# A change to a kernel

A Trainium2 kernel in raw Bass. Each change is traced through the code before it is run; then its result is given, and at the end why.

## The inputs

From the reference program:

~~~python
D_MODEL = 2048
BATCH = 1
SEQ = 256
DEPTH = 2
GRID_W = 64
CTX_LEN = 256
N_MIXERS = 2
N_LRU = (DEPTH + 1) // 2
N_ATT = DEPTH // 2
LRU_WIDTH = D_MODEL
LRU_BLOCKS = 16
LRU_BLOCK = LRU_WIDTH // LRU_BLOCKS
LRU_C = 8.0
CONV_W = 4
CONV_PAD = (2, 1)
ATT_HEAD_DIM = 64
ATT_HEADS = D_MODEL // (2 * ATT_HEAD_DIM)
ATT_V_DIM = 2 * ATT_HEAD_DIM
ATT_WIDTH = ATT_HEADS * ATT_V_DIM
ROPE_FREQS = ATT_HEAD_DIM // 4
ROPE_BASE = 10000.0
Q_BLOCK = 128
EPS = 1e-6
D_MIX = D_MODEL
SGU_WIDTH = D_MIX // 2
SGU_GROUPS = 8
SGU_GROUP_DIM = SGU_WIDTH // SGU_GROUPS
CHUNK = 128
ATTN_WIDTH = D_MIX - SGU_WIDTH
HEAD_DIM = 128
N_Q_HEADS = ATTN_WIDTH // HEAD_DIM
N_KV_HEADS = 2
KV_WIDTH = N_KV_HEADS * HEAD_DIM
ROPE_THETA = 10000.0
SPLIT_POINTS = (
    SGU_WIDTH,
    2 * SGU_WIDTH,
    3 * SGU_WIDTH,
    3 * SGU_WIDTH + ATTN_WIDTH,
    3 * SGU_WIDTH + ATTN_WIDTH + KV_WIDTH,
    3 * SGU_WIDTH + ATTN_WIDTH + 2 * KV_WIDTH,
)
KV_START = SPLIT_POINTS[3]
def setup_inputs(seed=0):
    out = dict(first_inputs(seed))
    for name, value in second_inputs(seed + 1).items():
        if name != "x":
            out[name + "_2"] = value
    return out
def setup_inputs(seed=0):
    import zlib
    import numpy as np
    out = dict(_drawn_inputs(seed))
    spreads = {}
    factors = {'lru_conv_b': 2.991,
     'lru_gate_b': 8.0,
     'att_q_norm': 8.0,
     'att_k_norm': 8.0,
     'att_lambda': 8.0,
     'att_subln': 5.278,
     'ctx_2': 6.038,
     'norm_w_2': 8.0,
     'b_mod_2': 7.638,
     'b_sgu_2': 8.0,
     'v_norm_w_2': 8.0,
     'q_norm_w_2': 8.0,
     'k_norm_w_2': 8.0}
    for name, (base, spread) in spreads.items():
        noise = np.random.default_rng([zlib.crc32(name.encode()), seed]).standard_normal(out[name].shape)
        drawn = base * np.exp(spread * noise) if base else spread * noise
        out[name] = __import__('jax').numpy.asarray(drawn.astype(out[name].dtype))
    for name, factor in factors.items():
        out[name] = (out[name] * factor).astype(out[name].dtype)
    return out
~~~

## The kernel

This version passes the check below. Parts that the changes do not touch are left out, as marked.

~~~python
from contextlib import ExitStack
import math
import numpy as np
import concourse.bass as bass
from concourse import mybir
F32 = mybir.dt.float32
F32R = mybir.dt.float32r
ALU = mybir.AluOpType
ACT = mybir.ActivationFunctionType
AX_X = mybir.AxisListType.X
P = 128
D = 2048
KT = D // P
T = 256
NT = 2 * T
TT = T // P
EPS = 1e-6
HALF = KT // 2
BLOCKS = 16
HEADS1 = 16
HD1 = 64
LAM_INIT = 0.8 - 0.6 * math.exp(-0.3)
GROUPS = 8
HEADS2 = 8
KV2 = 2
REP2 = HEADS2 // KV2
SCALE2 = float(P) ** -0.5
S_LRU = 0
S_LRU_OUT = S_LRU + 2 * BLOCKS
S_ATT = S_LRU_OUT + KT
S_ATT_OUT = S_ATT + 4 * HEADS1
S_NET2 = S_ATT_OUT + KT
L2_KV = 3 * GROUPS
L2_ATT = L2_KV + 2 * KV2
L2_OUT = L2_ATT + 2 * HEADS2
L2_STRIPS = L2_OUT + KT
N_STRIPS = S_NET2 + 2 * L2_STRIPS
MOD_FIRST = 8
SHIFT, SCALE, GATE = [0, 64, 112, 160], [16, 48, 96, 144], [32, 80, 128, 176]
U_OUT0 = 5 * (BLOCKS // 2)
U_ATT = U_OUT0 + KT
U_SGU = U_ATT + 4 * HEADS1
N_UNITS = U_SGU + 5 * GROUPS
F_OUT0 = 2 * BLOCKS
F_ATT = F_OUT0 + KT
F_SGU = F_ATT + 4 * (HEADS1 - 2)
C_LRU = MOD_FIRST
C_OUT0 = C_LRU + BLOCKS
C_ATT = C_OUT0 + KT
C_SGU = C_ATT + HEADS1
C_ALL = C_SGU + GROUPS
POOL_HALVES = (0, 1)
DVE_HALVES = tuple(h for h in range(2) if h not in POOL_HALVES)
_widths = dict(c=4 * KT, norm_g=4 * KT, conv_w=4 * BLOCKS, conv_b=BLOCKS, gate_b=4 * BLOCKS,
               lam=2 * BLOCKS, v_norm=2 * GROUPS, qk2=4, qk1=2, subln=1, att_lam=4)
TAB1, TAB2 = 2 * P + 2 * T, P + 2 * T
COL, _at = {}, 0
for _n, _w in _widths.items():
    COL[_n] = (_at, _at + _w)
    _at += _w
N_COLS = _at
def build(nc, ins, out):
    with ExitStack() as ctx:
        def sb(name, shape, dt=F32):
            return ctx.enter_context(nc.sbuf_tensor(name, shape, dt))
        def sems(phase, names):
            return {n: ctx.enter_context(nc.semaphore(phase + n)) for n in names.split()}
        xl = sb("xl", [P, KT, T])
        y = sb("y", [P, 2, KT, T])
        h_hi = sb("h_hi", [P, KT, NT], F32R)
        h_lo = sb("h_lo", [P, KT, NT], F32R)
        raw = sb("raw", [P, 4, HALF * P])
        w_hi = sb("w_hi", [P, 2, 2, HALF * P], F32R)
        w_lo = sb("w_lo", [P, 2, 2, HALF * P], F32R)
        cb = sb("cb", [P, 2, D])
        mod = sb("mod", [P, 192, 2])
        cols = sb("cols", [P, N_COLS])
        consts = sb("consts", [P, 2 * P + 2 + TAB1])
        small = sb("small", [P, 232])
        mw = sb("mw", [P, 2, D // 2])
        WORK = 4096
        work = sb("work", [P, WORK])
        psum = ctx.enter_context(nc.psum_tensor("psum", [P, 8, 512], F32))
        ident, ones = consts[:, 0:P], consts[:, P:2 * P]
        sel = consts[:, 2 * P:2 * P + 2]
        tab = consts[:, 2 * P + 2:2 * P + 2 + TAB1]
        ones64, rot1 = tab[:, 0:P], tab[:, P:2 * P]
        cos1, sin1 = (tab[:, 2 * P + n * T:2 * P + (n + 1) * T] for n in range(2))
        rot2 = tab[:, 0:P]
        cos2, sin2 = (tab[:, P + n * T:P + (n + 1) * T] for n in range(2))
        cond = mw[:, 0, 0:KT * 32].rearrange("p (k v) -> p k v", v=32)
        modrow = mw[:, 0, KT * 32:KT * 32 + 512]
        def col(name, a, n=1):
            return cols[:, bass.ds(COL[name][0] + a, n)]
        class Space:
            def __init__(self, *parts):
                self.parts = [[p, n, 0] for p, n in parts]
            def __call__(self, n):
                for part in self.parts:
                    if part[2] + n <= part[1]:
                        part[2] += n
                        return part[0][:, part[2] - n:part[2]]
                raise ValueError("work space")
        work_all = (work, WORK)
        xl_all = (xl[:, :, :].rearrange("p k t -> p (k t)"), KT * T)
        yc_all = (y[:, 1, :, :].rearrange("p k t -> p (k t)"), KT * T)
        cb_all = (cb[:, :, :].rearrange("p s k -> p (s k)"), 2 * D)
        def two(ap):
            return ap.rearrange("p (s t) -> p s t", s=2)
        _small_at = [0]
        def tiny(n):
            _small_at[0] += n
            assert _small_at[0] <= 232
            return small[:, _small_at[0] - n:_small_at[0]]
        neg_sp4, sp4 = tiny(2 * BLOCKS), tiny(2 * BLOCKS)
        half_gb = tiny(4 * BLOCKS)
        qg1, subg, lam_col = tiny(1), tiny(1), tiny(1)
        mod_a = tiny(2 * KT).rearrange("p (k s) -> p k s", s=2)
        eps_col, warm = tiny(1), tiny(1)
        rcol = tiny(NT // P)
        macc = tiny(5 * 4).rearrange("p (u s h) -> p u s h", s=2, h=2)
        S = sems(
            "", "consts_in cols_in x_in ctx2_in raw_in0 raw_in1 raw_in2 raw_in3 split_hi split_lo0 split_lo1 strip_done "
            "first_in0 first_in1 first_in2 first_in3 mw_in0 mw_in1 cb_in cb_tanh cb_ready mod_used junk_done macc_sum modrow_ready modcol_ps mod_cols "
            "pads_zero cond_tanh cond_ready start_dve start_act start_pe start_tab "
            "xa_done rcol_done rstd_ps mod_a_done xn_done sq_done sq_added ss_done sd_done rstd_done t_done hf_done hhi_done h_ready "
            "y_hi y_ready res_in0 res_in1 x_new out_stored "
        )
        raw_in = [S["raw_in0"], S["raw_in1"], S["raw_in2"], S["raw_in3"]]
        first_in = [S[f"first_in{q}"] for q in range(4)]
        mw_in = [S["mw_in0"], S["mw_in1"]]
        split_lo_done = [S["split_lo0"], S["split_lo1"]]
        res_in = [S["res_in0"], S["res_in1"]]
        L = sems("lru_", "gw_in0 gw_in1 u_evac conv_step xc_ready tg_done silu_done gate_done gates_tanh coef_step "
                 "coef_done m_done sqrt_done bx_done b_done scan_done ysum_done lru_y")
        gw_in = [L["gw_in0"], L["gw_in1"]]
        A = sems("att_", "k_evac q_evac v_evac tg sgl ssk ssq sso sdk sdq sdo rsk rsq rso kn qn rotk rotq kt1 kr qt1 qr "
                 "scores smax negmax expd rsum p1s attn attn_t attn_sb v_t v_sb av o_evac on att_y")
        G = sems("sgu_", "tab_in0 tab_in1 gu gv tz sz v_t sqv ssv sdv rsv vn s sb1 sb2 gu_y")
        B = sems("gqa_", "k_evac v_evac ssk sdk rsk kn rotk kt1 kr v_t v_sb "
                 "q_evac tz sz ssq sdq rsq qn rotq qt1 qr scores smax negmax expd rsum attn attn_t attn_sb av y2")
        def ge(eng, sem, value):
            if not (isinstance(value, int) and value <= 0):
                eng.wait_ge(sem, value)
        class Chain:
            def __init__(self, eng, sem, done, per):
                self.eng, self.sem, self.done, self.per, self.n = eng, sem, done, per, 0
            def __call__(self, ins):
                self.n += 1
                ins.then_inc(self.sem, 1)
                self.eng.wait_ge(self.sem, self.done + self.n)
            def close(self):
                assert self.n == self.per, (self.n, self.per)
        class Strip:
            def __init__(self, base, c, j=0, per=2):
                assert base % 2 == 0 and per % 2 == 0
                self.pair, self.par = (base + c) // 2 + (per // 2) * j, c % 2
                self.s = 2 * self.pair + self.par
        def load_strip(sp, pair, par, first=False):
            s = 2 * pair + par
            for half in range(2):
                if not first:
                    sp.wait_ge(split_lo_done[half], s - 1)
                sp.dma_start(raw[:, 2 * par + half, :], ins["weights"][2 * s + half]).then_inc(raw_in[2 * par + half], 16)
        def split_hi(act, pair, par, halves=(0, 1)):
            s = 2 * pair + par
            for half in halves:
                act.wait_ge(raw_in[2 * par + half], 16 * (pair + 1))
                if half == 0:
                    ge(act, S["strip_done"], s - 1)
                act.activation(w_hi[:, par, half, :], raw[:, 2 * par + half, :], ACT.Copy).then_inc(S["split_hi"], 1)
        def split_lo(eng, pair, par, halves=(0, 1)):
            s = 2 * pair + par
            for n, half in enumerate(halves):
                eng.wait_ge(S["split_hi"], 2 * s + half + 1)
                if n == 0:
                    ge(eng, S["strip_done"], s - 1)
                eng.tensor_tensor(w_lo[:, par, half, :], raw[:, 2 * par + half, :],
                                  w_hi[:, par, half, :].bitcast(F32), ALU.subtract).then_inc(split_lo_done[half], 1)
        def split_lo_pool(pool, pair, par):
            split_lo(pool, pair, par, POOL_HALVES)
        def split_lo_dve(dve, pair, par):
            split_lo(dve, pair, par, DVE_HALVES)
        def take_over(eng, s):
            for half in POOL_HALVES:
                eng.wait_ge(split_lo_done[half], s)
        def next_strip(split, eng, st):
            if not (isinstance(st.pair, int) and 2 * st.pair + st.par + 2 >= N_STRIPS):
                split(eng, st.pair + 1, st.par)
        def strip(pe, st, dst, n, operand=None):
            for half in range(2):
                pe.wait_ge(split_lo_done[half], st.s + 1)
                for kk in range(HALF):
                    k = half * HALF + kk
                    if operand is not None:
                        pe.wait_ge(operand[0], operand[1] + k + 1)
                    hi, lo = (w[:, st.par, half, kk * P:(kk + 1) * P] for w in (w_hi, w_lo))
                    pe.matmul(dst, hi, h_hi[:, k, 0:n], start=(k == 0), stop=False)
                    pe.matmul(dst, hi, h_lo[:, k, 0:n], start=False, stop=False)
                    mm = pe.matmul(dst, lo, h_hi[:, k, 0:n], start=False, stop=(k == KT - 1))
                if half == 1:
                    mm.then_inc(S["strip_done"], 1)
        pmod = psum[:, 7, :]
        def mod_products(pe, bank, chunk, q):
            for j in range(4):
                mm = pe.matmul(bank[32 * j:32 * j + 32, :], cond[:, 4 * q + j, :], chunk[:, j, :],
                               start=(q == 0), stop=(q == 3))
            mm.then_inc(S["mod_used"], 1)
        def mod_rows(act, m, bank):
            act.wait_ge(S["mod_used"], 4 * m + 4)
            ge(act, S["modcol_ps"], m)
            act.activation(modrow, bank, ACT.Copy).then_inc(S["modrow_ready"], 1)
        def mod_turn(pe, m, bank):
            pe.wait_ge(S["modrow_ready"], m + 1)
            for b in range(4):
                mm = pe.matmul(bank[:, 2 * b:2 * b + 2], modrow[:, b * P:(b + 1) * P], sel, start=True, stop=True)
            mm.then_inc(S["modcol_ps"], 1)
        def mod_add(dve, m, bank, at):
            dve.wait_ge(S["modcol_ps"], m + 1)
            slots = mod[:, bass.ds(4 * at, 4), :]
            dve.tensor_tensor(slots, bank[:, 0:8].rearrange("p (b s) -> p b s", s=2), slots, ALU.add).then_inc(S["mod_cols"], 1)
        USED0 = 4 * MOD_FIRST
        junk = work[:, WORK - 512:WORK].bitcast(mybir.dt.bfloat16)
        junk_sgu = y[:, 0, KT - 2:KT, :].rearrange("p k t -> p (k t)").bitcast(mybir.dt.bfloat16)
        def unit_load(sp, p):
            for half in range(2):
                sp.wait_ge(S["mod_used"], USED0 + 2 * p + half - 1)
                sp.dma_start(mw[:, half, :], ins["mod_units"][2 * p + half]).then_inc(mw_in[half], 16)
        def unit(dve, p, n, f, junk=junk):
            for half in range(2):
                dve.wait_ge(mw_in[half], 16 * (p + 1))
                part = slice(half * 1024, (half + 1) * 1024)
                ge(dve, S["junk_done"], 2 * f + half)
                dve.scalar_tensor_tensor(out=junk, in0=mw[:, half, :], scalar=0.5, in1=cb[:, 0, part], op0=ALU.mult, op1=ALU.mult,
                                         accum_out=macc[:, n, 0, half:half + 1]).then_inc(S["junk_done"], 1)
                dve.scalar_tensor_tensor(out=mw[:, half, :], in0=mw[:, half, :], scalar=0.5, in1=cb[:, 1, part], op0=ALU.mult,
                                         op1=ALU.mult, accum_out=macc[:, n, 1, half:half + 1]).then_inc(S["mod_used"], 1)
        def unit_lat(dve, p, n):
            for half in range(2):
                dve.wait_ge(mw_in[half], 16 * (p + 1))
                dve.scalar_tensor_tensor(out=mw[:, half, :], in0=mw[:, half, :], scalar=0.5, in1=cb[:, 0, half * 1024:(half + 1) * 1024],
                                         op0=ALU.mult, op1=ALU.mult, accum_out=macc[:, n, 0, half:half + 1]).then_inc(S["mod_used"], 1)
        def unit_sum(dve, p, base, parts, at):
            dve.wait_ge(S["mod_used"], USED0 + 2 * p)
            for n0, n, slot, conds in parts:
                dve.tensor_tensor(macc[:, n0:n0 + n, 0:conds, 0], macc[:, n0:n0 + n, 0:conds, 0],
                                  macc[:, n0:n0 + n, 0:conds, 1], ALU.add).then_inc(S["macc_sum"], 1)
            dve.wait_ge(S["macc_sum"], base + len(parts))
            for n0, n, slot, conds in parts:
                slots = mod[:, bass.ds(slot, n), 0:conds]
                ins_ = dve.tensor_tensor(slots, slots, macc[:, n0:n0 + n, 0:conds, 0], ALU.add)
            ins_.then_inc(S["mod_cols"], 1)
            dve.wait_ge(S["mod_cols"], at + 1)
        def cb_load(sp, net):
            for s in range(2):
                sp.dma_start(cb[:, s, :], ins["cond_rows"][2 * net + s]).then_inc(S["cb_in"], 16)
        def cb_tanh(act, net):
            act.wait_ge(S["cb_in"], 16 + 32 * (net + 1))
            for n in range(4):
                s, half = divmod(n, 2)
                ge(act, S["cb_ready"], 4 * net + n - 1)
                act.activation(mw[:, half, :], cb[:, s, half * 1024:(half + 1) * 1024], ACT.Tanh, scale=0.5).then_inc(S["cb_tanh"], 1)
        def cb_silu(dve, net):
            for n in range(4):
                s, half = divmod(n, 2)
                dve.wait_ge(S["cb_tanh"], 4 * net + n + 1)
                part = cb[:, s, half * 1024:(half + 1) * 1024]
                dve.scalar_tensor_tensor(out=part, in0=mw[:, half, :], scalar=1.0, in1=part, op0=ALU.add, op1=ALU.mult).then_inc(S["cb_ready"], 1)
            dve.wait_ge(S["cb_ready"], 4 * net + 4)
        def normalize_bufs(space):
            return dict(rstd=space(NT), t=[space(NT) for _ in range(2)], hf=[space(NT) for _ in range(2)])
# ... lines 272 to 276 left out
        SS_BANK = 6
        added_base = [(KT - 2) * l for l in range(5)]
        hs4 = nb["hf"] + nb["t"]
        def norm_pe(pe, l):
            pe.wait_ge(S["sq_added"], added_base[l + 1])
            for n, sq in enumerate((acc, sqb[0], sqb[1])):
                if n > 0:
                    pe.wait_ge(S["sq_done"], KT * (l + 1) - 2 + n)
# ... lines 285 to 293 left out
        def norm_sqrt(act, l):
            act.wait_ge(S["ss_done"], l + 1)
            act.activation(rcol, psum[:, SS_BANK, 0:NT // P], ACT.Sqrt, scale=1.0 / D, bias=eps_col).then_inc(S["sd_done"], 1)
            if l > 0:
                split_hi(act, layer_strip[l] // 2, 1, halves=(0,))
            act.wait_ge(S["rstd_ps"], l + 1)
            act.activation(nb["rstd"], psum[:, SS_BANK, :], ACT.Copy).then_inc(S["rstd_done"], 1)
            if l > 0:
                split_hi(act, layer_strip[l] // 2, 1, halves=(1,))
        def norm_reciprocal(dve, l):
            dve.wait_ge(S["sd_done"], l + 1)
            dve.reciprocal(rcol, rcol).then_inc(S["rcol_done"], 1)
# ... lines 306 to 318 left out
        def norm_pool(pool, l):
            pool.wait_ge(S["xa_done"], KT * l)
            pool.wait_ge(S["rstd_done"], l + 1)
            with pool.Fori(0, KT // 4) as j:
                for c in range(4):
                    k = 4 * j + c
                    pool.wait_ge(S["h_ready"], KT * l + k - 3)
                    pool.tensor_tensor(hs4[c][:, 0:T], y[:, 0, k, :], nb["rstd"][:, 0:T], ALU.mult).then_inc(S["t_done"], 1)
# ... lines 327 to 333 left out
            def context(k, c):
                dve.wait_ge(S["h_ready"], KT * l + k - 3)
                dve.scalar_tensor_tensor(out=hs4[c][:, T:NT], in0=y[:, 1, k, :], scalar=mod_a[:, bass.ds(k, 1), 1],
                                         in1=nb["rstd"][:, T:NT], op0=ALU.mult, op1=ALU.mult).then_inc(S["hf_done"], 1)
            def low(k, c):
                dve.wait_ge(S["hhi_done"], KT * l + k + 1)
                for s in range(2):
                    part = slice(s * T, (s + 1) * T)
                    ins_ = dve.scalar_tensor_tensor(out=h_lo[:, k, part], in0=hs4[c][:, part], scalar=mod[:, bass.ds(SHIFT[l] + k, 1), s],
                                                    in1=h_hi[:, k, part].bitcast(F32), op0=ALU.add, op1=ALU.subtract)
                ins_.then_inc(S["h_ready"], 1)
# ... lines 345 to 355 left out
        SHIFT_READY = [MOD_FIRST, C_ATT, C_SGU, C_ALL]
        GATE_READY = [C_OUT0, C_SGU, C_ALL, C_ALL]
# ... lines 358 to 364 left out
        def y_view(l, k):
            return y[:, :, k, :] if wide[l] else y[:, 0, k, :]
        def h_view(h, l, k):
            return two(h[:, k, :]) if wide[l] else h[:, k, 0:T]
        OUT_REST = KT - 1
        OUT_REST2 = KT - 6
        def to_high(act, l, k0, k1):
            if k0 == 0:
                act.wait_ge(S["strip_done"], out_strip[l])
            for k in range(k0, k1):
                if l < 2:
                    act.wait_ge(y_sem[l], k + 1)
                elif k < GROUPS:
                    act.wait_ge(G["gu_y"], GROUPS * (l - 2) + k + 1)
                else:
                    act.wait_ge(B["y2"], HEADS2 * (l - 2) + k - GROUPS + 1)
                act.activation(h_view(h_hi, l, k), y_view(l, k), ACT.Copy).then_inc(S["y_hi"], 1)
        def to_low(dve, l, k0, k1):
            for k in range(k0, k1):
                dve.wait_ge(S["y_hi"], KT * l + k + 1)
                dve.tensor_tensor(h_view(h_lo, l, k), y_view(l, k), h_view(h_hi, l, k).bitcast(F32),
                                  ALU.subtract).then_inc(S["y_ready"], 1)
# ... lines 387 to 402 left out
        def out_pe(pe, l):
            n = n_of[l]
            out_first(pe, l, OUT_REST, KT, strips=(0,))
            out_first(pe, l, OUT_REST2, KT, strips=(1,))
            with pe.Fori(1, KT // 2) as j:
                for c in range(2):
                    st = Strip(out_strip[l], c, j)
                    pe.wait_ge(S["x_new"], KT * l + 2 * j + c - 1)
                    strip(pe, st, psum[:, c, 0:n], n)
        def out_act(act, l):
            to_high(act, l, OUT_REST, KT)
            def squares(j, c):
                m = 2 * j + c
                act.wait_ge(S["x_new"], KT * l + m + 1)
                if not (isinstance(j, int) and j == 0):
                    act.wait_ge(S["sq_added"], added_base[l + 1] + m - 1)
                if not wide[l]:
                    act.wait_ge(S["ctx2_in"], 16)
                act.activation(sqb[c][:, 0:T], xl[:, m, :], ACT.Square)
                act.activation(sqb[c][:, T:NT], y[:, 1, m, :], ACT.Square).then_inc(S["sq_done"], 1)
            def tile(j, c, last):
                st = Strip(out_strip[l], c, j)
                near_end = isinstance(j, int) and j == KT // 2 - 1
                last = last or near_end and c == 1
                if near_end and l < 3:
                    squares(j, c)
                act.wait_ge(S["strip_done"], st.s + 1)
                if not last:
                    next_strip(split_hi, act, st)
                if not near_end and l < 3:
                    squares(j, c)
# ... lines 434 to 443 left out
            def fetch(m, c, first):
                if not first:
                    pool.wait_ge(S["x_new"], KT * l + m - 1)
                if l == 0:
                    pool.dma_start(res[c], ins["x_t"][m]).then_inc(res_in[c], 16)
                else:
                    pool.dma_start(res[c][:, T:NT], ins["ctx2_t"][m]).then_inc(res_in[c], 16)
            def add(m, c, first):
                pool.wait_ge(S["sq_done"], KT * (l + 1) + m + 1)
                if first:
                    pool.tensor_copy(acc, sqb[c]).then_inc(S["sq_added"], 1)
                elif not isinstance(m, int) or m < KT - 2:
                    pool.wait_ge(S["sq_added"], added_base[l + 1] + m)
                    pool.tensor_tensor(acc, acc, sqb[c], ALU.add).then_inc(S["sq_added"], 1)
                pool.tensor_tensor(y[:, 0, m, :], xl[:, m, :], mod_a[:, bass.ds(m, 1), 0].to_broadcast([P, T]),
                                   ALU.mult).then_inc(S["xa_done"], 1)
# ... lines 460 to 517 left out
        U_BANK, G_BANK, GATE_BANK = 0, 1, 2
        CONV_W = 4
        def lru_pool(pool):
            def gates(b, par):
                pool.dma_start(lw["gw"][par], ins["gate_w"][b].rearrange("p (g d) -> p g d", g=4)).then_inc(gw_in[par], 16)
            def block(j, par, first=False, last=False):
                b = 2 * j + par
                if not (first or last):
                    pool.wait_ge(L["gate_done"], 4 * b)
                    gates(b + 1, 1 - par)
                for c in range(2):
                    next_strip(split_lo_pool, pool, Strip(S_LRU, 2 * par + c, j, 4))
# ... lines 530 to 542 left out
            def block(j, par, first=False):
                b = 2 * j + par
                su, sg = Strip(S_LRU, 2 * par, j, 4), Strip(S_LRU, 2 * par + 1, j, 4)
                ge(pe, L["u_evac"], b)
                strip(pe, su, psum[:, U_BANK, :], NT, operand=(S["h_ready"], 0) if first else None)
                ge(pe, L["silu_done"], b)
                strip(pe, sg, psum[:, G_BANK, :], NT)
                pe.wait_ge(L["xc_ready"], b + 1)
                pe.wait_ge(gw_in[par], 16 * (j + 1))
                for g in range(4):
                    ge(pe, L["gates_tanh"], 4 * (b - 1) + g + 1)
                    pe.matmul(psum[:, GATE_BANK + g, :], lw["gw"][par][:, g, :], lw["xc"], start=True, stop=True).then_inc(L["gate_done"], 1)
# ... lines 555 to 564 left out
        def lru_act(act):
            def block(j, par, last=False):
                def high(k0, k1):
                    if last:
                        to_high(act, 0, k0, k1)
# ... lines 570 to 580 left out
                for d in range(2):
                    for g, dst in enumerate((lw["tr"][d], lw["ti"][d])):
                        act.wait_ge(L["gate_done"], 4 * b + 2 * d + g + 1)
                        act.activation(dst, psum[:, GATE_BANK + 2 * d + g, :], ACT.Tanh, scale=0.5,
# ... lines 585 to 610 left out
        SUM_ATT = SUM_OUT0 + KT
        SUM_SGU = SUM_ATT + HEADS1
        def lru_dve(dve):
# ... lines 614 to 617 left out
            def block(j, par, last=False):
                def low(k0, k1):
                    if last:
                        to_low(dve, 0, k0, k1)
# ... lines 622 to 660 left out
                hs = lw["tr"]
                for d, (a, bb) in enumerate(((slice(T, NT), NT - 1), (slice(NT - 1, T - 1, -1), T))):
                    dve.wait_ge(L["b_done"], 2 * b + d + 1)
                    dve.tensor_tensor_scan(hs[d][:, a], lw["a"][d][:, a], lw["ti"][d][:, a], 0.0, ALU.mult, ALU.add).then_inc(L["scan_done"], 1)
                for d, (a, bb) in enumerate(((slice(0, T), NT - 1), (slice(T - 1, None, -1), T))):
                    dve.wait_ge(L["scan_done"], 4 * b + d + 1)
                    dve.tensor_tensor_scan(hs[d][:, a], lw["a"][d][:, a], lw["ti"][d][:, a], hs[d][:, bb:bb + 1],
# ... lines 668 to 688 left out
        def rounds(eng, body, n, lag, peel=2):
            for i in range(peel):
                body(i // 2, i % 2)
            with eng.Fori(peel // 2, n // 2) as j:
                for par in range(2):
                    body(j, par)
            for i in range(n, n + lag):
                body(i // 2, i % 2)
        def live(i, n):
            return not isinstance(i, int) or 0 <= i < n
# ... lines 699 to 705 left out
        K_BANK, Q_BANK, S_BANK, R_BANK, V_BANK, O_BANK, M_BANK = 0, 1, 2, 4, 4, 5, 6
        def att_strip(j, par, c):
            return Strip(S_ATT, 4 * par + c, j, 8)
        def att_pool(pool):
            take_over(pool, S_ATT + 2)
            with pool.Fori(0, HEADS1 // 2) as j:
                for par in range(2):
                    for c in range(4):
                        next_strip(split_lo_pool, pool, att_strip(j, par, c))
# ... lines 715 to 861 left out
        def att_dve(dve):
            kg = col("qk1", 1)
            def units(j, par, c):
                i = 2 * j + par
                if isinstance(i, int) and i < 2:
                    order = [[0], [1], [2], [3]] if i == 0 else [[0, 1], [2, 3], [], []]
                    for n in order[c]:
                        unit_lat(dve, U_ATT + 4 * i + n, n)
                    if i == 1 and c == 3:
                        cb_silu(dve, 1)
                else:
                    unit(dve, U_ATT + 4 * i + c, c, F_ATT + 4 * (i - 2) + c)
            def body(j, par):
                i = 2 * j + par
# ... lines 876 to 907 left out
                if here:
# ... lines 909 to 943 left out
                    else:
                        part = (0, 4, SCALE[2] + 4 * (i - 2), 2)
                    unit_sum(dve, U_ATT + 4 * i + 4, SUM_ATT + i, [part], C_ATT + i)
            rounds(dve, body, HEADS1, 2)
        gsp = Space(work_all)
# ... lines 949 to 952 left out
        GU_BANK, GV_BANK, GZ_BANK, GT_BANK, GS_BANK = range(5)
        def sgu_strip(lay, j, par, c):
            return Strip(S_NET2 + lay * L2_STRIPS, 3 * par + c, j, 6)
        def sgu_pool(pool, lay):
            base = GROUPS * lay
            def table(g, par, first):
                if not first:
                    pool.wait_ge(G["gu_y"], base + g - 1)
                pool.dma_start(tabs[par], ins["sgu_tab"][base + g]).then_inc([G["tab_in0"], G["tab_in1"]][par], 16)
            def splits(j, par, cs):
                if lay == 0:
                    for c in cs:
                        next_strip(split_lo_pool, pool, sgu_strip(lay, j, par, c))
            def group(j, par, more=True):
                splits(j, par, (0,))
                if more:
                    table(2 * j + par + 1, 1 - par, False)
                splits(j, par, (1, 2))
# ... lines 971 to 1047 left out
            def tiles(ap):
                return ap[:, 0:n].rearrange("p (t d) -> p t d", d=P)
# ... lines 1050 to 1108 left out
        def kv_strip(lay, c):
            return Strip(S_NET2 + lay * L2_STRIPS + L2_KV, c)
# ... lines 1111 to 1179 left out
        def gqa_strip(lay, j, par, c):
            return Strip(S_NET2 + lay * L2_STRIPS + L2_ATT, 2 * par + c, j, 4)
# ... lines 1182 to 1363 left out
                if older:
                    dve.wait_ge(B["av"], base + i - 1)
                    tile = GROUPS + i - 2
                    if wide_:
                        dve.scalar_tensor_tensor(out=y[:, :, tile, :], in0=two(psum[:, 7, :]), scalar=0.5, in1=two(sz3[par]),
                                                 op0=ALU.mult, op1=ALU.mult).then_inc(B["y2"], 1)
                    else:
                        dve.scalar_tensor_tensor(out=y[:, 0, tile, :], in0=psum[:, 7, 0:T], scalar=0.5, in1=sz3[par][:, 0:T],
                                                 op0=ALU.mult, op1=ALU.mult).then_inc(B["y2"], 1)
                if here:
                    dve.wait_ge(B["tz"], base + i + 1)
                    dve.scalar_tensor_tensor(out=sz3[par][:, 0:n], in0=sz3[par][:, 0:n], scalar=1.0, in1=psum[:, 1, 0:n],
                                             op0=ALU.add, op1=ALU.mult).then_inc(B["sz"], 1)
            rounds(dve, body, HEADS2, 2)
        zt = Space((work[:, 6 * NT:WORK], WORK - 6 * NT))
        ctan = zt(4 * KT)
        sp_n, sp_z, sp_w, sp_r = (zt(2 * BLOCKS) for _ in range(4))
        lam_p, lam_e = zt(2), zt(2)
        LOG1P = [1.0 / (2 * n + 1) for n in range(8, 0, -1)]
        y_slots = y[:, 0, :, :].rearrange("p k t -> p (k t)").rearrange("p (a j c) -> p a j c", a=2, j=4)
        cb_slots = cb[:, :, :].rearrange("p a (j c) -> p a j c", j=4)
        first_slot = [cb_slots[:, 0, :, :], cb_slots[:, 1, :, :], y_slots[:, 0, :, :], y_slots[:, 1, :, :]]
        first_bank = [pmod, psum[:, 5, :]]
        def start_pool(pool):
            pool.memset(cond, 0.0).then_inc(S["start_tab"], 1)
            pool.memset(eps_col, EPS).then_inc(S["start_tab"], 1)
            def load(m, q, first):
                if not first:
                    pool.wait_ge(S["mod_used"], 4 * (m - 1) + q + 1)
                pool.dma_start(first_slot[q], ins["mod_weights"][4 * m + q]).then_inc(first_in[q], 16)
            for q in range(4):
                load(0, q, True)
            with pool.Fori(1, MOD_FIRST) as m:
                for q in range(4):
                    load(m, q, False)
        def start_act(act):
            act.wait_ge(S["cols_in"], 16)
            act.activation(ctan, col("c", 0, 4 * KT), ACT.Tanh, scale=0.5).then_inc(S["cond_tanh"], 1)
            act.wait_ge(S["start_dve"], 1)
            act.activation(sp_z, sp_z, ACT.Exp, scale=-1.0).then_inc(S["start_act"], 1)
            act.wait_ge(S["start_pe"], 1)
            act.activation(lam_e, psum[:, 0, 0:2], ACT.Exp).then_inc(S["start_act"], 1)
            act.wait_ge(S["x_in"], 32)
            def square(k, par, first):
                if not first:
                    act.wait_ge(S["sq_added"], k - 1)
                act.activation(sqb[par][:, 0:T], xl[:, k, :], ACT.Square)
                act.activation(sqb[par][:, T:NT], y[:, 1, k, :], ACT.Square).then_inc(S["sq_done"], 1)
            for par in range(2):
                square(par, par, True)
            with act.Fori(1, KT // 2) as j:
                for par in range(2):
                    square(2 * j + par, par, False)
            for c in range(2):
                split_hi(act, 0, c)
            act.wait_ge(S["start_tab"], 2)
            mod_rows(act, 0, first_bank[0])
            norm_sqrt(act, 0)
            def high(j):
                for c in range(4):
                    act.wait_ge(S["hf_done"], 4 * j + c + 1)
                    act.activation(h_hi[:, 4 * j + c, :], hs4[c], ACT.Copy).then_inc(S["hhi_done"], 1)
            mod_rows(act, 1, first_bank[1])
            high(0)
            with act.Fori(1, MOD_FIRST // 2) as j:
                for par in range(2):
                    mod_rows(act, 2 * j + par, first_bank[par])
                high(j)
        def start_dve(dve):
            n = [0]
            def step(ins_):
                n[0] += 1
                ins_.then_inc(S["start_dve"], 1)
                dve.wait_ge(S["start_dve"], n[0])
            dve.wait_ge(S["cols_in"], 16)
            lam = col("lam", 0, 2 * BLOCKS)
            dve.scalar_tensor_tensor(out=sp_z, in0=lam, scalar=-1.0, in1=lam, op0=ALU.mult, op1=ALU.max)
            dve.tensor_tensor(lam_p[:, 0:1], col("att_lam", 0), col("att_lam", 1), ALU.mult)
            dve.tensor_scalar(half_gb, col("gate_b", 0, 4 * BLOCKS), 0.5, None, ALU.mult)
            dve.tensor_scalar(qg1, col("qk1", 0), float(HD1) ** -0.5, None, ALU.mult)
            dve.tensor_scalar(subg, col("subln", 0), (1.0 - LAM_INIT) * 0.5, None, ALU.mult)
            dve.tensor_scalar(sp_n, lam, -1.0, 0.0, ALU.mult, ALU.max)
            step(dve.tensor_tensor(lam_p[:, 1:2], col("att_lam", 2), col("att_lam", 3), ALU.mult))
            dve.wait_ge(S["cond_tanh"], 1)
            step(dve.scalar_tensor_tensor(out=ctan, in0=ctan, scalar=1.0, in1=col("c", 0, 4 * KT), op0=ALU.add, op1=ALU.mult))
            dve.wait_ge(S["start_tab"], 1)
            dve.tensor_scalar(cond[:, :, 0:4].rearrange("p k v -> p v k"), ctan.rearrange("p (v k) -> p v k", v=4),
                              0.5, None, ALU.mult).then_inc(S["cond_ready"], 1)
            dve.wait_ge(S["start_act"], 1)
            step(dve.tensor_scalar(sp_w, sp_z, 2.0, None, ALU.add))
            step(dve.reciprocal(sp_w, sp_w))
            step(dve.tensor_tensor(sp_w, sp_w, sp_z, ALU.mult))
            step(dve.tensor_tensor(sp_z, sp_w, sp_w, ALU.mult))
            step(dve.tensor_scalar(sp_r, sp_z, LOG1P[0], None, ALU.mult))
            for c in LOG1P[1:]:
                step(dve.scalar_tensor_tensor(out=sp_r, in0=sp_r, scalar=c, in1=sp_z, op0=ALU.add, op1=ALU.mult))
            step(dve.scalar_tensor_tensor(out=sp_r, in0=sp_r, scalar=1.0, in1=sp_w, op0=ALU.add, op1=ALU.mult))
            step(dve.scalar_tensor_tensor(out=sp_r, in0=sp_r, scalar=2.0, in1=sp_n, op0=ALU.mult, op1=ALU.add))
            dve.tensor_scalar(sp4, sp_r, 4.0, None, ALU.mult)
            step(dve.tensor_scalar(neg_sp4, sp_r, -4.0, None, ALU.mult))
            dve.wait_ge(S["start_act"], 2)
            step(dve.tensor_tensor(lam_col, lam_e[:, 0:1], lam_e[:, 1:2], ALU.subtract))
            step(dve.tensor_scalar(lam_col, lam_col, LAM_INIT, None, ALU.add))
            def add(k, par):
                dve.wait_ge(S["sq_done"], k + 1)
                dve.wait_ge(S["sq_added"], k)
                dve.tensor_tensor(acc, acc, sqb[par], ALU.add).then_inc(S["sq_added"], 1)
            dve.wait_ge(S["sq_done"], 1)
            dve.tensor_copy(acc, sqb[0]).then_inc(S["sq_added"], 1)
            add(1, 1)
            with dve.Fori(1, KT // 2 - 1) as j:
                for par in range(2):
                    add(2 * j + par, par)
            for c in range(2):
                split_lo(dve, 0, c)
            dve.wait_ge(S["cb_in"], 16)
            mod_add(dve, 0, first_bank[0], 0)
            norm_reciprocal(dve, 0)
            dve.wait_ge(S["rstd_done"], 1)
            for x, s in ((xl[:, :, :], 0), (y[:, 1, :, :], 1)):
                dve.tensor_tensor(x, x, nb["rstd"][:, s * T:(s + 1) * T].unsqueeze(1).to_broadcast([P, KT, T]),
                                  ALU.mult).then_inc(S["xn_done"], 1)
            def modulate(j, first=False):
                ks = bass.ds(4 * j, 4)
                dve.wait_ge(S["mod_cols"], 2 * j + 2)
                dve.scalar_tensor_tensor(
                    out=mod_a[:, ks, :], in0=mod[:, bass.ds(16 + 4 * j, 4), :], scalar=1.0,
                    in1=col("norm_g", 4 * j, 4).unsqueeze(2).to_broadcast([P, 4, 2]),
                    op0=ALU.add, op1=ALU.mult).then_inc(S["mod_a_done"], 1)
                dve.wait_ge(S["mod_a_done"], j + 1)
                dve.wait_ge(S["xn_done"], 2)
                if not first:
                    dve.wait_ge(S["h_ready"], 4 * j)
                for c in range(4):
                    k = 4 * j + c
                    for s, x in enumerate((xl[:, bass.ds(k, 1), :], y[:, 1, bass.ds(k, 1), :])):
                        ins_ = dve.tensor_scalar(hs4[c][:, s * T:(s + 1) * T].unsqueeze(1), x, mod_a[:, bass.ds(k, 1), s],
                                                 mod[:, bass.ds(k, 1), s], ALU.mult, ALU.add)
                    ins_.then_inc(S["hf_done"], 1)
                for c in range(4):
                    k = 4 * j + c
                    dve.wait_ge(S["hhi_done"], k + 1)
                    dve.tensor_tensor(h_lo[:, k, :], hs4[c], h_hi[:, k, :].bitcast(F32), ALU.subtract).then_inc(S["h_ready"], 1)
            mod_add(dve, 1, first_bank[1], 4)
            modulate(0, True)
            with dve.Fori(1, MOD_FIRST // 2) as j:
                for par in range(2):
                    mod_add(dve, 2 * j + par, first_bank[par], j + 4 * par)
                modulate(j)
        def start_pe(pe):
            pe.wait_ge(S["consts_in"], 16)
            pe.wait_ge(S["start_dve"], 1)
            pe.matmul(psum[:, 0, 0:2], ones, lam_p, start=True, stop=True).then_inc(S["start_pe"], 1)
            pe.wait_ge(S["cond_ready"], 1)
            def products(m, par):
                if not (isinstance(m, int) and m < 2):
                    pe.wait_ge(S["mod_cols"], m - 1)
                for q in range(4):
                    pe.wait_ge(first_in[q], 16 * (m + 1))
                    mod_products(pe, first_bank[par], first_slot[q], q)
            products(0, 0)
            products(1, 1)
            mod_turn(pe, 0, first_bank[0])
            norm_pe(pe, 0)
            with pe.Fori(1, MOD_FIRST // 2) as j:
                for par in range(2):
                    products(2 * j + par, par)
                    mod_turn(pe, 2 * j + par - 1, first_bank[1 - par])
            mod_turn(pe, MOD_FIRST - 1, first_bank[1])
        block = ctx.enter_context(nc.Block())
        @block.sync
        def _(sp):
            sp.dma_start(cols[:, :], ins["cols"]).then_inc(S["cols_in"], 16)
            sp.dma_start(consts[:, :], ins["consts"]).then_inc(S["consts_in"], 16)
            sp.dma_start(mod[:, :, :], ins["mod_bias"]).then_inc(S["cb_in"], 16)
            x_t = ins["x_t"].rearrange("k p t -> p k t")
            sp.dma_start(xl[:, :, :], x_t[:, :, 0:T]).then_inc(S["x_in"], 16)
            sp.dma_start(y[:, 1, :, :], x_t[:, :, T:NT]).then_inc(S["x_in"], 16)
            for par in range(2):
                load_strip(sp, 0, par, True)
            sp.wait_ge(S["mod_used"], 4 * (MOD_FIRST - 2))
            for par in range(2):
                load_strip(sp, 1, par)
            sp.wait_ge(S["mod_used"], USED0)
            cb_load(sp, 0)
            sp.wait_ge(S["cb_ready"], 4)
            with sp.Fori(0, BLOCKS // 2) as j:
                unit_load(sp, 5 * j)
                load_strip(sp, 2 * j + 2, 0)
                unit_load(sp, 5 * j + 1)
                load_strip(sp, 2 * j + 2, 1)
                unit_load(sp, 5 * j + 2)
                unit_load(sp, 5 * j + 3)
                load_strip(sp, 2 * j + 3, 0)
                unit_load(sp, 5 * j + 4)
                load_strip(sp, 2 * j + 3, 1)
            with sp.Fori(0, KT // 2) as j:
                for c in range(2):
                    unit_load(sp, U_OUT0 + 2 * j + c)
                    load_strip(sp, S_LRU_OUT // 2 + 2 + j, c)
            for n in range(8):
                unit_load(sp, U_ATT + n)
                load_strip(sp, S_ATT // 2 + 2 + n // 2, n % 2)
            sp.wait_ge(S["mod_used"], USED0 + 2 * (U_ATT + 8))
            cb_load(sp, 1)
            sp.wait_ge(S["cb_ready"], 8)
            with sp.Fori(4, 2 * HEADS1) as j:
                for c in range(2):
                    unit_load(sp, U_ATT + 2 * j + c)
                    load_strip(sp, S_ATT // 2 + 2 + j, c)
            with sp.Fori(S_ATT_OUT // 2 + 2, S_NET2 // 2 + 2) as pair:
                for par in range(2):
                    load_strip(sp, pair, par)
            sp.wait_ge(A["qr"], HEADS1)
            sp.dma_start(tab[:, 0:TAB2], ins["tab2"]).then_inc(S["consts_in"], 16)
            with sp.Fori(0, GROUPS // 2) as j:
                for c in range(10):
                    unit_load(sp, U_SGU + 10 * j + c)
                    if c not in (3, 4, 8, 9):
                        n = c if c < 3 else c - 2
                        load_strip(sp, S_NET2 // 2 + 2 + 3 * j + n // 2, n % 2)
            with sp.Fori(S_NET2 // 2 + 2 + 3 * GROUPS // 2, N_STRIPS // 2) as pair:
                for par in range(2):
                    load_strip(sp, pair, par)
            for k in range(0, KT, 2):
                sp.wait_ge(S["x_new"], 3 * KT + k + 2)
                sp.dma_start(out[k:k + 2].rearrange("k p t -> p k t"), xl[:, k:k + 2, :]).then_inc(S["out_stored"], 16)
            sp.wait_ge(S["out_stored"], 16 * KT // 2)
        @block.gpsimd
        def _(pool):
            start_pool(pool)
            lru_pool(pool)
            out_pool(pool, 0)
            norm_pool(pool, 1)
            att_pool(pool)
            pool.wait_ge(A["att_y"], HEADS1)
            pool.dma_start(y[:, 1, :, :], ins["ctx2_t"].rearrange("k p t -> p k t")).then_inc(S["ctx2_in"], 16)
            out_pool(pool, 1)
            for lay in range(2):
                norm_pool(pool, 2 + lay)
                sgu_pool(pool, lay)
                out_pool(pool, 2 + lay)
        @block.scalar
        def _(act):
            start_act(act)
            lru_act(act)
            out_act(act, 0)
            norm_act(act, 1)
            att_act(act)
            out_act(act, 1)
            for lay in range(2):
                norm_act(act, 2 + lay)
                sgu_act(act, lay)
                kv_act(act, lay)
                gqa_act(act, lay)
                out_act(act, 2 + lay)
        @block.vector
        def _(dve):
            start_dve(dve)
            lru_dve(dve)
            out_dve(dve, 0)
            norm_dve(dve, 1)
            att_dve(dve)
            out_dve(dve, 1)
            for lay in range(2):
                norm_dve(dve, 2 + lay)
                sgu_dve(dve, lay)
                kv_dve(dve, lay)
                gqa_dve(dve, lay)
                out_dve(dve, 2 + lay)
        @block.tensor
        def _(pe):
            start_pe(pe)
            lru_pe(pe)
            out_pe(pe, 0)
            norm_pe(pe, 1)
            att_pe(pe)
            out_pe(pe, 1)
            for lay in range(2):
                norm_pe(pe, 2 + lay)
                sgu_pe(pe, lay)
                kv_pe(pe, lay)
                gqa_pe(pe, lay)
                out_pe(pe, 2 + lay)
def _strips(w, columns, rows=range(KT)):
    tiles = w.reshape(KT, P, -1, P)[list(rows)][:, :, columns, :]
    tiles = tiles.reshape(2, HALF, P, len(columns), P).transpose(3, 0, 2, 1, 4)
    return np.ascontiguousarray(tiles).reshape(2 * len(columns), P, HALF * P)
def _stream(i):
    parts = [
        _strips(i["lru_w_in"][0], [c for b in range(BLOCKS) for c in (b, BLOCKS + b)]),
        _strips(i["lru_w_out"][0], list(range(KT))),
        _strips(i["att_w_in"][0], [c for h in range(HEADS1) for c in (HEADS1 + h, h, 2 * HEADS1 + h, 3 * HEADS1 + h)]),
        _strips(i["att_w_out"][0], list(range(KT))),
    ]
    u, v, z, q, k, zb = 0, 8, 16, 24, 32, 36
    heads = [kv * REP2 + r for r in range(REP2) for kv in range(KV2)]
    order = ([c for g in range(GROUPS) for c in (u + g, v + g, z + g)] + [k, k + 1, k + 2, k + 3]
             + [c for h in heads for c in (q + h, zb + h)])
    for lay in range(2):
        parts += [_strips(i["w_in_2"][lay], order), _strips(i["w_out_2"][lay], list(range(KT)), list(range(GROUPS)) + [GROUPS + h for h in heads])]
    return np.concatenate(parts)
def _mod_first(i):
    w = i["mod_w"][0][:, 0:2 * D].reshape(4, 4, P, MOD_FIRST, 512)
    w = w.transpose(3, 0, 2, 1, 4)
    order = [m // 2 + MOD_FIRST // 2 * (m % 2) for m in range(MOD_FIRST)]
    return np.ascontiguousarray(w[order]).reshape(4 * MOD_FIRST, P, 4, 512)
def _unit_slots():
    slots = []
    for b in range(BLOCKS):
        slots += [GATE[0] + 2 * b]
        slots += [GATE[1] + b // 2] if b % 2 else []
        slots += [GATE[0] + 2 * b + 1]
    slots += [SHIFT[1] + m for m in range(KT)]
    slots += [GATE[1] + 8 + n for n in range(8)]
    slots += [SCALE[2] + n for n in range(4 * (HEADS1 - 2))]
    for g in range(GROUPS):
        slots += [SCALE[3] + 8 + 3 * g + n for n in range(3)] + [GATE[3] + 2 * g + n for n in range(2)]
    return slots
def _mod_tiles():
    where = {}
    for l in range(4):
        for part, start in enumerate((SHIFT[l], SCALE[l], GATE[l])):
            for k in range(KT):
                where[start + k] = (l, part * KT + k)
    return where
def _mod_units(i):
    w = np.concatenate([i["mod_w"], i["w_mod_2"]])
    where = _mod_tiles()
    out = np.empty((N_UNITS, 2, P, D // 2), np.float32)
    for p, slot in enumerate(_unit_slots()):
        l, t = where[slot]
        out[p] = w[l][:, t * P:(t + 1) * P].T.reshape(P, 2, D // 2).transpose(1, 0, 2)
    return out.reshape(2 * N_UNITS, P, D // 2)
def _mod_bias(i):
    b = np.concatenate([i["mod_b"], i["b_mod_2"]])
    where = _mod_tiles()
    cols = [b[where[s][0]][where[s][1] * P:(where[s][1] + 1) * P] for s in range(192)]
    return np.ascontiguousarray(np.repeat(np.stack(cols, 1)[:, :, None], 2, axis=2))
def _columns(i):
    def f(a):
        return a.reshape(-1, P).T
    qk1 = np.concatenate([np.tile(i[n][0], 2)[:, None] for n in ("att_q_norm", "att_k_norm")], axis=1)
    att_lam = np.zeros((P, 4), np.float32)
    att_lam[:HD1] = i["att_lambda"][0].T
    parts = dict(
        c=f(np.concatenate([i["c"].ravel(), i["c_ctx"], i["c_2"].ravel(), i["c_ctx_2"]])),
        norm_g=f(np.concatenate([i["norm_g"], i["norm_w_2"]])),
        conv_w=f(i["lru_conv_w"][0].reshape(4, BLOCKS, P).transpose(1, 0, 2)),
        conv_b=f(i["lru_conv_b"][0]),
        gate_b=f(i["lru_gate_b"][0].transpose(2, 0, 1, 3)),
        lam=f(i["lru_lambda"][0].reshape(2, BLOCKS, P).transpose(1, 0, 2)),
        v_norm=f(i["v_norm_w_2"]),
        qk2=f(np.concatenate([i["q_norm_w_2"], i["k_norm_w_2"]])),
        qk1=qk1, subln=f(i["att_subln"]), att_lam=att_lam)
    return np.ascontiguousarray(np.concatenate([parts[n] for n in _widths], axis=1))
def _constants():
    f = np.float32
    same = np.kron(np.eye(2), np.ones((HD1, HD1)))
    def rotation(half):
        r = np.zeros((P, P))
        for d in range(P):
            if d % (2 * half) < half:
                r[d + half, d] = -1.0
            else:
                r[d - half, d] = 1.0
        return r
    sel = np.zeros((P, 2))
    for j in range(4):
        for s in range(2):
            sel[32 * j + s, s] = 1.0
    row, colm = (np.arange(T) // 64).astype(f), (np.arange(T) % 64).astype(f)
    def tables(freqs, copies):
        inv = (f(10000.0) ** (-np.arange(freqs, dtype=f) / f(freqs))).astype(f)
        ang = np.concatenate([np.tile(pos[None, :] * inv[:, None], (2, 1)) for pos in (row, colm)])
        ang = np.tile(ang, (copies, 1)).astype(f)
        return [np.cos(ang), np.sin(ang)]
    parts = [np.eye(P), np.ones((P, P)), sel, same, rotation(16)] + tables(16, 2)
    tab2 = [rotation(32)] + tables(32, 1)
    return [np.ascontiguousarray(np.concatenate(p, axis=1).astype(f)) for p in (parts, tab2)]
def kernel(**inputs):
    import concourse.bacc as bacc
    from concourse.bass_utils import run_bass_kernel_spmd
    i = {n: np.asarray(a) for n, a in inputs.items()}
    def feature_major(x):
        return x.reshape(T, KT, P).transpose(1, 2, 0)
    b = np.broadcast_to(i["b_sgu_2"].reshape(2 * GROUPS, 1, P), (2 * GROUPS, P, P))
    consts, tab2 = _constants()
    arrays = {
        "weights": _stream(i),
        "mod_weights": _mod_first(i),
        "mod_units": _mod_units(i),
        "mod_bias": _mod_bias(i),
        "cond_rows": np.ascontiguousarray(np.broadcast_to(
            np.stack([i[n].reshape(D) for n in ("c", "c_ctx", "c_2", "c_ctx_2")])[:, None, :], (4, P, D))),
        "cols": _columns(i),
        "consts": consts,
        "tab2": tab2,
        "x_t": np.ascontiguousarray(np.concatenate([feature_major(i["x"]), feature_major(i["ctx"])], axis=2)),
        "ctx2_t": np.ascontiguousarray(feature_major(i["ctx_2"])),
        "gate_w": np.ascontiguousarray(i["lru_gate_w"][0].transpose(2, 3, 0, 1, 4)).reshape(BLOCKS, P, 4 * P),
        "sgu_tab": np.ascontiguousarray(np.concatenate(
# ... lines 1766 to 1768 left out
    ins = {n: nc.dram_tensor("in_" + n, a.shape, mybir.dt.from_np(a.dtype), kind="ExternalInput").ap()
           for n, a in arrays.items()}
    out = nc.dram_tensor("out_t", (KT, P, T), F32, kind="ExternalOutput").ap()
# ... lines 1772 to 1775 left out
~~~

## The check

Each version is built for the chip and then run in the instruction-level simulator with its race detector on. The run must end, and the outputs must be finite and agree with the reference within bounds. A version can fail by a data race, a semaphore race, a deadlock, NaN or inf, wrong values, a read of memory that it has not written, or a refusal by the build. The simulator fills memory that was never written with NaN and refuses most reads of bytes that still belong to an earlier tile.

## Change 1, to the kernel above

~~~diff
--- before.py
+++ after.py
@@ -49,7 +49,7 @@
 C_ATT = C_OUT0 + KT
 C_SGU = C_ATT + HEADS1
 C_ALL = C_SGU + GROUPS
-POOL_HALVES = (0, 1)
+POOL_HALVES = ()
 DVE_HALVES = tuple(h for h in range(2) if h not in POOL_HALVES)
 _widths = dict(c=4 * KT, norm_g=4 * KT, conv_w=4 * BLOCKS, conv_b=BLOCKS, gate_b=4 * BLOCKS,
                lam=2 * BLOCKS, v_norm=2 * GROUPS, qk2=4, qk1=2, subln=1, att_lam=4)
~~~

### Trace

1. The diff has one hunk. `POOL_HALVES` goes from `(0, 1)` to `()`, so `DVE_HALVES` goes from `()` to `(0, 1)`. This reaches `split_lo_pool`, `split_lo_dve` and `take_over`, the buffers `w_lo` and `raw`, the semaphores `split_lo0` and `split_lo1`, and through them `load_strip` on the sync queue and `strip` on the tensor queue. No shape or address changes.

2. `split_lo_pool(pool, pair, par)` now iterates `halves=()` and emits neither a wait nor a subtract. `take_over` loops over no halves and emits no wait. Every later `split_lo_done[half]` increment must therefore come from Vector. `start_dve` calls `split_lo(dve, 0, c)` directly for strips 0 and 1, giving count 2 on both semaphores; that part is unchanged. The calls to `split_lo_dve` lie in omitted parts of the Vector functions.

3. Is the operand legal on Vector? It is the same `tensor_tensor` subtract over SBUF that `start_dve` already issues there: `raw[:, 2 * par + half, :]` minus `w_hi[...].bitcast(F32)`. Both inputs start at partition 0, so the different-quadrant hang that the Trainium skill (VectorE: DVE Perf Modes) describes does not arise. No space is added.

4. Is a split ordered with its buffers? It waits `S["split_hi"]` at 2s+half+1, which follows `raw_in`, and `S["strip_done"]` at s-1, so the matmuls of strip s-2 have finished with `w_lo[:, par]`. The reload of `raw` waits `split_lo_done[half]` at s-1. With one incrementing engine the count follows strip order. The missing `take_over` waits cost nothing for that count.

5. Does Pool now run too far ahead? In `lru_pool`, `gates(b + 1, 1 - par)` still waits `L["gate_done"]` at 4*b, so the overwritten `gw` half is free. After `att_pool`, the `A["att_y"]` wait guards the DMA into `y[:, 1]`. The head of `out_pool` is left out, so whether the first `fetch` into `res` is guarded stays open.

6. Splits and modulation units now share one in-order Vector stream, so the sync queue's order matters. In the first LRU trip j=0, sync issues unit 0, then strip 4, which waits `split_lo_done` at 3 (strip 2 split), then unit 1. Strip 5 waits at 4 (strip 3 split), then come units 2 and 3. A Vector order of unit 0, split 2, unit 1, split 3 satisfies this. `lru_dve` is partly left out; no fault is shown there. The out loop, one unit then one strip per tile, permits the same alternation.

7. Attention start: `for n in range(8): unit_load(sp, U_ATT + n)` then `load_strip(sp, S_ATT // 2 + 2 + n // 2, n % 2)`. Trip n loads strip S_ATT+4+n and waits `split_lo_done` at S_ATT+n+3, so strip S_ATT+n+2 must be split. By `next_strip` with `att_strip(j, par, c)`, that split belongs to head i=n//4, position c=n%4. Hence unit n+1 cannot load before the split at position n.

8. Head 0: `order` is `[[0], [1], [2], [3]]`. Unit 3 at c=3 needs the split at c=2, which comes earlier. This closes if each position splits in turn.

9. Head 1: `order` is `[[0, 1], [2, 3], [], []]`. At c=1, `units` runs `unit_lat(dve, U_ATT + 7, 3)`, which waits `mw_in` for unit U_ATT+7. Sync issues that load only after trip n=6, whose `load_strip` for S_ATT+10 waits `split_lo_done` at S_ATT+9, meaning strip S_ATT+8 split. That split is the c=2 one: its current strip is S_ATT+6. With Vector issuing splits position by position, it stands behind unit U_ATT+7 in the same stream. Vector waits for sync, and sync waits for Vector.

10. Could something else break the cycle? Pool supplied that split before; it now emits nothing. The tensor queue only waits on `split_lo_done`. The one escape is a Vector body that issues the c=2 split before `units` at c=1, and those lines of `att_dve` are left out. If the body held no split at all, `strip` on the tensor queue would wait for ever instead.

11. Later places: for head 2 onward the unit at position c needs only the split at c-1, so plain alternation would do. The SGU order cannot be settled, because its Vector body is omitted.

12. Ranking: the cycle among unit U_ATT+7, the reload of strip S_ATT+10 and the split of strip S_ATT+8 is the strongest finding, independent of timing under the per-position order. An early `fetch` race by Pool is only possible. The forecast is a hang at the second attention head.

Verdict before the run: it deadlocks (chance of passing: 23 in 100).

### Result

The version deadlocked.

~~~text
DeadlockException: Deadlock detected!
simulate(): machine quiescent with 14 timeline(s) still parked — deadlock:
  Core 0: SP waits for DVE, DVE waits for SP.
  The program has branches, so an instruction said to be still to come may never run.
  Core 0: SP is stuck at I-419 (DMACopy, kernel.py:164): split_lo0 (Sem109) is 56 and must be >= 57. DVE I-6001 (TensorTensor, kernel.py:178) would add 1, but comes 6 instructions after I-5991, where DVE is stuck; 67 more instructions would add to it.
  Core 0: DVE is stuck at I-5991 (TensorScalarPtr, kern
~~~

## Trying a fix

Step 9 found it. SP's 57 is `s - 1` for strip 58 = S_ATT+10; split_lo0 at 56 means strips 0 to 55 are split, so strip 56 = S_ATT+8 is missing. The cut DVE entry is likely `unit_lat` on unit U_ATT+7, ahead of that split.

~~~diff
--- before.py
+++ after.py
@@ -865,5 +865,5 @@
                 i = 2 * j + par
                 if isinstance(i, int) and i < 2:
-                    order = [[0], [1], [2], [3]] if i == 0 else [[0, 1], [2, 3], [], []]
+                    order = [[0], [1], [2], [3]] if i == 0 else [[0, 1], [2], [3], []]
                     for n in order[c]:
                         unit_lat(dve, U_ATT + 4 * i + n, n)
~~~

Count 56 implies that the split at c=1 precedes `units` there. Unit U_ATT+7 now follows the split of strip 56 at c=2, which releases the reload of strip 58 and then the unit's load. The condition-row load still needs the split at c=3, likely before `cb_silu`. The unit count is unchanged. The chief risk is the left-out SGU order, where five units share three split positions and could form the same cycle, or an unguarded Pool fetch. Chance of passing: 62 in 100.

The patched version passed the check.

The run confirms that taking unit `U_ATT + 7` at position 2, behind the split of strip 56, removes the cycle; it was not run on a chip. The printed message is cut before it names the wait of DVE; the patch moves only that unit, so its pass is what ties the wait to unit `U_ATT + 7`. The patch cures the fault with no wait added or removed, and Vector keeps every split. It gives up only the earlier use of that one unit. The forecast's SGU order and Pool fetch rested on left-out lines, and neither failed in this run.

## Why change 1 failed

An in-order stream cannot wait for a load that is held back by a later instruction of the same stream. The rule comes from the code and the message. In the passing kernel Pool supplied the split from its own stream, so Vector could take two units at position 1 and the reload still went ahead. A chip would hang too (not run): the debugging page of the Trainium skill lists unsatisfiable semaphore waits as a hang cause.

The trace in hindsight. The forecast was right, and step 9 decided it. Step 9 assumed the order of splits and units in the left-out lines of `att_dve`, and step 10 named what would break that assumption. The count and the message show that the split of strip 55, at position 1, came before the blocked unit, and the one at position 2 after it. Step 10's other branch, a body with no split, is settled: I-6001 would add one. The early `fetch` of step 5 and the SGU order of step 11 stay unread in the printed code.

To carry over. When work moves from one engine's stream to another that also consumes loads, compare the load queue's issue order with the new stream's consumption order in every trip, irregular heads and peeled trips included, counting the semaphore value each load needs.
